# A change to a kernel

A Trainium2 kernel in raw Bass. Each change is traced through the code before it is run; then its result is given, and at the end why.

## The inputs

From the reference program:

~~~python
D_MODEL = 2048
BATCH = 1
SEQ = 1024
DEPTH = 1
DEC_BATCH = 1
DEC_SEQ = 64
PAST_LEN = 128
CHUNK = 64
D_SSM = D_MODEL // 2
D_ATT = D_MODEL // 2
D_INNER = D_SSM + D_ATT
SSM_GROUP = 16
N_GROUPS = D_SSM // SSM_GROUP
STATE_DIM = 64
HEAD_DIM = 128
N_HEADS = D_ATT // HEAD_DIM
Q_BLOCK = 128
D_PROJ = 2 * D_SSM + 4 * D_ATT + N_HEADS
EPS = 1e-6
F_BIAS_INIT = 3.0
DT_MIN = 0.001
DT_MAX = 0.1
kernel_name = "hymba_s5_fox_streaming_encoder"
~~~

The reference program's inputs, by name, type and shape:

~~~text
x_prompt: float32 [1, 1024, 2048]
x_sample: float32 [1, 64, 2048]
cache_k: float32 [1, 1, 128, 8, 128]
cache_v: float32 [1, 1, 128, 8, 128]
cache_logf: float32 [1, 1, 128, 8]
state_ssm_re: float32 [1, 1, 64, 64]
state_ssm_im: float32 [1, 1, 64, 64]
norm_gain: float32 [1, 2048]
w_in: float32 [1, 2048, 6152]
b_f: float32 [1, 8]
q_norm_gain: float32 [1, 128]
k_norm_gain: float32 [1, 128]
ssm_log_dt: float32 [1, 64]
ssm_a_re: float32 [1, 64, 64]
ssm_a_im: float32 [1, 64, 64]
ssm_b_re: float32 [1, 64, 64, 16]
ssm_b_im: float32 [1, 64, 64, 16]
ssm_c_re: float32 [1, 64, 16, 64]
ssm_c_im: float32 [1, 64, 16, 64]
ssm_d: float32 [1, 64, 16]
w_glu: float32 [1, 1024, 1024]
b_glu: float32 [1, 1024]
ssm_out_norm: float32 [1, 1024]
att_out_norm: float32 [1, 1024]
w_out: float32 [1, 2048, 2048]
~~~

## The kernel

This version passes the check below. Parts that the changes do not touch are left out, as marked.

~~~python
import math
from contextlib import ExitStack
import concourse.bass as bass
import concourse.mybir as mybir
D_MODEL, SEQ, DEC, PAST = 2048, 1024, 64, 128
D_SSM = D_ATT = 1024
NH, HD = 8, 128
NG, GC, NP = 64, 16, 64
D_PROJ = 2 * D_SSM + 4 * D_ATT + NH
EPS = 1e-6
P = 128
TOK = SEQ + DEC
KT = D_MODEL // P
TT = SEQ // P + 1
L = 8
NB = SEQ // L
NBS = DEC // L
SC = NB + 1 + NBS
HC = SC + 1
RAW, SPL = 4, 2
PIECE = 2
NLV = 7
AR, AI, WR, WI, MG, H0 = 0, 9, 18, 25, 32, 33
NPR = 35
PKW = NPR * 4 + 4 * 4 * GC + 1
COLS = ((0, 512), (512, 512), (1024, 64))
MAGIC = 12582912.0
NEG = -1e30
def build_kernel(nc, x_prompt, x_sample, cache_k, cache_v, cache_logf, state_ssm_re, state_ssm_im,
                 norm_gain, w_in, b_f, q_norm_gain, k_norm_gain, ssm_log_dt, ssm_a_re, ssm_a_im,
                 ssm_b_re, ssm_b_im, ssm_c_re, ssm_c_im, ssm_d, w_glu, b_glu,
                 ssm_out_norm, att_out_norm, w_out,
                 y_prompt, y_sample, k_prompt, v_prompt, logf_prompt, hre_prompt, him_prompt,
                 k_sample, v_sample, logf_sample, hre_sample, him_sample):
    f32, r32, bf16, i32 = mybir.dt.float32, mybir.dt.float32r, mybir.dt.bfloat16, mybir.dt.int32
    ALU, ACT, AX = mybir.AluOpType, mybir.ActivationFunctionType, mybir.AxisListType
    ds = bass.ds
    V, S, G, T = nc.vector, nc.scalar, nc.gpsimd, nc.tensor
    ctx = ExitStack()
    sems, phase = {}, [0]
    def sem(name):
        if name not in sems:
            sems[name] = nc.alloc_semaphore(name=f"{name}_{phase[0]}")
        return sems[name]
    def stand(eng, name):
        eng.sem_inc(sem("stand_" + name), 1)
    def free_semaphores():
        nc.clear_and_free_semaphores(list(sems.values()))
        nc.all_engine_barrier()
        sems.clear()
        phase[0] += 1
    def pool_of(stack):
        def sb(name, shape, dt=f32):
            return stack.enter_context(nc.sbuf_tensor(name, shape, dt))
        return sb
    class Order:
        def __init__(self, eng, name):
            self.eng, self.sem, self.base, self.n = eng, sem(name), 0, 0
        def step(self, ins):
            ins.then_inc(self.sem, 1)
            self.n += 1
            return self.base + self.n
        def then(self, ins):
            self.eng.wait_ge(self.sem, self.step(ins))
        def enter(self, it, per):
            self.start, self.per = self.n, per
            self.base = it * per
        def leave(self, count):
            assert self.n - self.start == self.per, ("steps", self.sem, self.n - self.start, self.per)
            self.base, self.n = 0, self.start + self.per * count
    def scratch(name, shape):
        return nc.dram_tensor(name, shape, f32).ap()
# ... lines 73 to 84 left out
    with ctx:
# ... lines 86 to 92 left out
        epsc = sb("epsc", [P, 1])
        wraw = sb("wraw", [P, RAW, PIECE, P])
        whi = sb("whi", [P, SPL, PIECE, P], r32)
        wlo = sb("wlo", [P, SPL, PIECE, P], r32)
        GB = ctx.enter_context(nc.psum_tensor("GB", [P, 3 * 512], f32))
        TB = ctx.enter_context(nc.psum_tensor("TB", [P, 5 * 512], f32))
        class Weights:
            def __init__(self, tag, view, xh, xl):
                self.view, self.xh, self.xl, self.tag = view, xh, xl, tag
                self.w_in = [sem(f"{tag}_w_in{i}") for i in range(RAW)]
                self.hi, self.lo, self.mm = sem(f"{tag}_w_hi"), sem(f"{tag}_w_lo"), sem(f"{tag}_w_mm")
            def load(self, eng, m, s, col, k):
                eng.wait_ge(self.lo, m + 1)
                eng.dma_start(wraw[:, s % RAW], self.view[:, k:k + PIECE, ds(col, P)]).then_inc(self.w_in[s % RAW], 16)
            def split_hi(self, m, s, loads):
                S.wait_ge(self.w_in[s % RAW], 16 * loads)
                S.wait_ge(self.mm, m + 1)
                S.copy(whi[:, s % SPL], wraw[:, s % RAW]).then_inc(self.hi, 1)
            def split_lo(self, m, s):
                V.wait_ge(self.hi, m + 1)
                V.tensor_tensor(wlo[:, s % SPL], wraw[:, s % RAW], whi[:, s % SPL].bitcast(f32),
                                ALU.subtract).then_inc(self.lo, 1)
            def multiply(self, m, s, k, first, last, bank=GB):
                T.wait_ge(self.lo, m + 1 + RAW)
                for kk in range(PIECE):
                    for w, x in ((whi, self.xh), (whi, self.xl), (wlo, self.xh)):
                        for b, (c, n) in enumerate(COLS):
                            ins = T.matmul(bank[:, c:c + n], w[:, s % SPL, kk], x[:, k + kk, c:c + n],
                                           start=first and kk == 0 and w is whi and x is self.xh,
                                           stop=last and kk == PIECE - 1 and w is wlo)
                ins.then_inc(self.mm, 1)
            def multiplied(self, m):
                return m + 1 + SPL
            def credit(self, which):
                if which == "pe":
                    T.sem_inc(self.mm, SPL)
                else:
                    V.sem_inc(self.lo, RAW)
        xs_stack = ctx.enter_context(ExitStack())
        XH = xs_stack.enter_context(nc.sbuf_tensor("XH", [P, KT, TOK], r32))
        XL = xs_stack.enter_context(nc.sbuf_tensor("XL", [P, KT, TOK], r32))
        with ExitStack() as st:
            sbp = pool_of(st)
            xt = sbp("xt", [P, 2, D_MODEL])
            gain = sbp("gain", [P, D_MODEL])
            junk = sbp("junk", [P, 1])
            ssq = sbp("ssq", [P, TT, 3])
            vin = sbp("vin", [34, P])
            pin = sbp("pin", [32, 5, P])
            ldt = sbp("ldt", [32, 2])
            cin = sbp("cin", [P, 8, P])
            braw = sbp("braw", [P, 2, 512])
            prm = sbp("prm", [P, 5, 32])
            dtt = sbp("dtt", [P, 32])
            ath = sbp("ath", [P, 2, 32])
            arg = sbp("arg", [P, 14, 32])
            trg = sbp("trg", [P, 2, 14, 32])
            wk = sbp("wk", [P, 2, 14 * 32])
            mag = sbp("mag", [P, 9, 32])
            wki = sbp("wki", [P, 256], i32)
            cf = sbp("cf", [P, 8, 32])
            tmpb = wraw[:].rearrange("p a b c -> p (a b c)").rearrange("p (i n) -> p i n", i=2)
            pk = sbp("pk", [P, 8, PKW])
            ld_x = [sem("ld_x0"), sem("ld_x1")]
            ld_gain, ld_par, ld_c, st_pk = sem("ld_gain"), sem("ld_par"), sem("ld_c"), sem("st_pk")
            ident_done, par_t, par_ev = sem("ident_done"), sem("par_t"), sem("par_ev")
            sq_done, xs_done, x_t, x_hi, x_lo = (sem(n) for n in ("sq_done", "xs_done", "x_t", "x_hi", "x_lo"))
            sqrt_done, ssq_v, trg_in, trg_sin, c_t, pk_done = (
                sem(n) for n in ("sqrt_done", "ssq_v", "trg_in", "trg_sin", "c_t", "pk_done"))
            rows = [P] * (TT - 1) + [DEC]
            def pkv(row, n=1):
                return pk[:, :, 4 * row:4 * (row + n)].rearrange("p j (n q) -> p n j q", q=4)
            block = ctx.enter_context(ExitStack())
            with nc.Block() as block:
                @block.sync
                def _(sp):
                    def row128(a):
                        return a.rearrange("o (r p) -> (o r) p", p=P)
                    sp.dma_start(xt[:, 0], x_prompt[0, 0:P]).then_inc(ld_x[0], 16)
                    sp.dma_start(gain[:], norm_gain[0:1, :].to_broadcast([P, D_MODEL])).then_inc(ld_gain, 16)
                    for i, a in enumerate((ssm_a_re, ssm_a_im, state_ssm_re, state_ssm_im)):
                        a = a[0, 0] if len(a.shape) == 4 else a[0]
                        i = i if i < 2 else i + 1
                        sp.dma_start(pin[:, i].rearrange("r (g p) -> r g p", g=2),
                                     a.rearrange("(r g) p -> r g p", g=2)).then_inc(ld_par, 16)
                    sp.dma_start(ldt[:], ssm_log_dt[0].rearrange("(r g) -> r g", g=2)).then_inc(ld_par, 16)
                    sp.dma_start(vin[0:8], ssm_d[0].rearrange("(r g) c -> r (g c)", g=8)).then_inc(ld_par, 16)
                    sp.dma_start(vin[8:16], row128(b_glu)).then_inc(ld_par, 16)
                    sp.dma_start(vin[16:24], row128(ssm_out_norm)).then_inc(ld_par, 16)
                    sp.dma_start(vin[24:32], row128(att_out_norm)).then_inc(ld_par, 16)
                    sp.dma_start(vin[32:33], q_norm_gain).then_inc(ld_par, 16)
                    sp.dma_start(vin[33:34], k_norm_gain).then_inc(ld_par, 16)
                    for i, a in enumerate((ssm_c_re, ssm_c_im)):
                        for q in range(4):
                            for g in range(2):
                                src = a[0].rearrange("(q r g) c p -> q g r c p", q=4, g=2)[q, g]
                                sp.dma_start(cin[:, 4 * i + q, g * NP:(g + 1) * NP],
                                             src).then_inc(ld_c, 16)
                    for i, a in enumerate((ssm_b_re, ssm_b_im)):
                        for g in range(2):
                            sp.dma_start(braw[g * NP:(g + 1) * NP, i].rearrange("p (r c) -> p r c", c=GC),
                                         a[0].rearrange("(r g) p c -> g p r c", g=2)[g]).then_inc(ld_c, 16)
                    for m in range(1, TT):
# ... lines 196 to 217 left out
                def _(act):
                    act.wait_ge(ident_done, 2)
                    o = Order(act, "act_order")
                    def x_square(m):
                        act.wait_ge(ld_x[m % 2], 16 * (m // 2 + 1))
                        n = rows[m]
                        for h in range(2):
                            last = S.activation(GB[0:n, 0:1024], xt[0:n, m % 2, 1024 * h:1024 * (h + 1)], ACT.Square,
                                                accum_out=ssq[0:n, m, h:h + 1])
                            if h == 0:
                                o.then(last)
                        last.then_inc(sq_done, 1)
                        act.wait_ge(ssq_v, m + 1)
                        S.activation(ssq[0:n, m, 2:3], ssq[0:n, m, 0:1], ACT.Sqrt).then_inc(sqrt_done, 1)
                    def x_split(m):
                        n = rows[m]
                        for b in range(4):
                            act.wait_ge(x_t, 4 * m + b + 1)
                            S.copy(XH[:, 4 * b:4 * b + 4, m * P:m * P + n],
                                   TB[:, b * 512:(b + 1) * 512].rearrange("p (k t) -> p k t", k=4)[:, :, 0:n]
                                   ).then_inc(x_hi, 1)
# ... lines 239 to 248 left out
                def _(pe):
# ... lines 250 to 257 left out
                    def tiles(m):
                        n = rows[m]
                        pe.wait_ge(xs_done, m + 1)
                        for b in range(4):
                            if m:
                                pe.wait_ge(x_lo, 4 * (m - 1) + b + 1)
                            for k in range(4):
                                c = b * 512 + k * P
                                ins = T.transpose(TB[:, c:c + n], xt[0:n, m % 2, (4 * b + k) * P:(4 * b + k + 1) * P],
                                                  ident[0:n, 0:n])
                            ins.then_inc(x_t, 1)
                    for m in range(TT):
                        tiles(m)
                        if m == 0:
                            pe.wait_ge(ld_c, 16 * 20)
                            for i in range(8):
                                if i == 4:
                                    pe.wait_ge(par_ev, 3)
                                elif i == 0:
                                    pe.wait_ge(par_ev, 2)
                                ins = T.transpose(TB[:, 4 * 512 + (i % 4) * P:4 * 512 + (i % 4 + 1) * P], cin[:, i], ident[:])
                                if i % 4 == 3:
                                    ins.then_inc(c_t, 1)
                @block.vector
                def _(dve):
                    o = Order(dve, "dve_order")
                    dt_bc = sem("dt_bc")
                    def x_scale(m):
                        n = rows[m]
                        dve.wait_ge(sq_done, m + 1)
                        o.then(V.tensor_tensor(ssq[0:n, m, 0:1], ssq[0:n, m, 0:1], ssq[0:n, m, 1:2], ALU.add))
                        V.tensor_scalar(ssq[0:n, m, 0:1], ssq[0:n, m, 0:1], 1.0 / D_MODEL, EPS, ALU.mult, ALU.add
                                        ).then_inc(ssq_v, 1)
                        dve.wait_ge(sqrt_done, m + 1)
                        v, y, t = ssq[0:n, m, 0:1], ssq[0:n, m, 1:2], ssq[0:n, m, 2:3]
                        o.then(V.reciprocal(y, t))
                        o.then(V.tensor_tensor(t, y, y, ALU.mult))
                        o.then(V.scalar_tensor_tensor(t, t, -0.5, v, ALU.mult, ALU.mult))
                        o.then(V.scalar_tensor_tensor(y, t, 1.5, y, ALU.add, ALU.mult))
                        if m == 0:
                            dve.wait_ge(ld_gain, 16)
                        V.scalar_tensor_tensor(xt[0:n, m % 2], xt[0:n, m % 2], ssq[0:n, m, 1:2], gain[0:n],
                                               ALU.mult, ALU.mult).then_inc(xs_done, 1)
                    def x_rest(m):
                        n = rows[m]
                        for b in range(4):
                            dve.wait_ge(x_hi, 4 * m + b + 1)
                            tb = TB[:, b * 512:(b + 1) * 512].rearrange("p (k t) -> p k t", k=4)[:, :, 0:n]
                            V.tensor_tensor(XL[:, 4 * b:4 * b + 4, m * P:m * P + n], tb,
                                            XH[:, 4 * b:4 * b + 4, m * P:m * P + n].bitcast(f32),
                                            ALU.subtract).then_inc(x_lo, 1)
                    def exp_poly(out, x, n):
                        t, r = wk[:, 0, 0:n], wk[:, 1, 0:n]
                        o.then(V.tensor_scalar(x, x, -87.0, 88.0, ALU.max, ALU.min))
                        o.then(V.tensor_scalar(t, x, 1.0 / math.log(2.0), MAGIC, ALU.mult, ALU.add))
                        o.then(V.tensor_scalar(t, t, -MAGIC, None, ALU.add))
                        o.then(V.scalar_tensor_tensor(r, t, -0.693359375, x, ALU.mult, ALU.add))
                        o.then(V.scalar_tensor_tensor(r, t, 2.12194440e-4, r, ALU.mult, ALU.add))
                        o.then(V.tensor_scalar(out, r, 1.0 / 5040, None, ALU.mult))
                        for c in (1.0 / 720, 1.0 / 120, 1.0 / 24, 1.0 / 6, 0.5, 1.0):
                            o.then(V.scalar_tensor_tensor(out, out, c, r, ALU.add, ALU.mult))
                        o.then(V.tensor_scalar(out, out, 1.0, None, ALU.add))
                        o.then(V.tensor_scalar(wki[:, 0:n], t, 127.0, 8388608.0, ALU.add, ALU.mult))
                        o.then(V.tensor_tensor(out, out, wki[:, 0:n].bitcast(f32), ALU.mult))
# ... lines 322 to 336 left out
                    V.tensor_copy(cre, TB[:, 4 * 512:5 * 512].rearrange("p (j c) -> p j c", j=8)).then_inc(par_ev, 1)
                    dve.wait_ge(c_t, 2)
                    o.then(V.tensor_copy(cim, TB[:, 4 * 512:5 * 512].rearrange("p (j c) -> p j c", j=8)))
                    x_scale(2)
                    x_rest(1)
                    exp_poly(dtt[:], prm[:, 2], 32)
                    o.then(V.tensor_tensor(ath[:], prm[:, 0:2], dtt[:].unsqueeze(1).to_broadcast([P, 2, 32]), ALU.mult))
                    for k in range(14):
                        f = float(k + 1) if k < 8 else float(L << (k - 7))
                        last = o.step(V.tensor_scalar(arg[:, k], ath[:, 1], f, None, ALU.mult))
                    dve.wait_ge(o.sem, last)
                    argf = arg[:].rearrange("p a b -> p (a b)")
                    C1, C2, C3 = 6.28125, 1.9350051879882812e-3, 3.0199159819567e-7
                    for i, quarter in ((0, 0.25), (1, 0.0)):
                        t = wk[:, i]
                        r = trg[:, i].rearrange("p a b -> p (a b)")
                        o.then(V.tensor_scalar(t, argf, 1.0 / (2 * math.pi), quarter, ALU.mult, ALU.add))
                        o.then(V.tensor_scalar(t, t, MAGIC, None, ALU.add))
                        o.then(V.tensor_scalar(t, t, -MAGIC, None, ALU.add))
                        o.then(V.scalar_tensor_tensor(r, t, -C1, argf, ALU.mult, ALU.add))
                        o.then(V.scalar_tensor_tensor(r, t, -C2, r, ALU.mult, ALU.add))
                        o.then(V.scalar_tensor_tensor(r, t, -C3, r, ALU.mult, ALU.add))
                        if quarter:
                            o.then(V.tensor_scalar(r, r, math.pi / 2, None, ALU.add))
                        ins = V.tensor_scalar(r, r, -3.1415925, 3.1415925, ALU.max, ALU.min)
                        if quarter:
                            o.then(ins)
                        else:
                            ins.then_inc(trg_in, 1)
                    dve.wait_ge(trg_in, 1)
                    x_scale(3)
                    x_rest(2)
                    for k in range(8):
                        last = o.step(V.tensor_scalar(mag[:, k + 1], ath[:, 0], float(k + 1), None, ALU.mult))
                    dve.wait_ge(o.sem, last)
                    xm = tmpb[:, 0, 0:256]
                    o.then(V.tensor_copy(xm, mag[:, 1:9].rearrange("p a b -> p (a b)")))
                    exp_poly(mag[:, 1:9].rearrange("p a b -> p (a b)"), xm, 256)
                    x_scale(4)
                    x_rest(3)
                    dve.wait_ge(trg_sin, 1)
                    o.then(V.memset(pkv(AR), 1.0))
                    o.then(V.memset(pkv(AI), 0.0))
                    def as_jq(a):
                        return a.rearrange("p n (j q) -> p n j q", q=4)
                    for k in range(8):
                        V.tensor_tensor(pkv(AR + 1 + k), as_jq(mag[:, k + 1:k + 2]), as_jq(trg[:, 0, k:k + 1]), ALU.mult)
                        last = o.step(V.tensor_tensor(pkv(AI + 1 + k), as_jq(mag[:, k + 1:k + 2]),
                                                      as_jq(trg[:, 1, k:k + 1]), ALU.mult))
                    for lv in range(NLV):
                        o.step(V.tensor_copy(pkv(WR + lv), as_jq(trg[:, 0, 7 + lv:8 + lv])))
                        o.step(V.tensor_scalar(pkv(WI + lv), as_jq(trg[:, 1, 7 + lv:8 + lv]), -1.0, None, ALU.mult))
                    o.step(V.tensor_copy(pkv(MG), as_jq(mag[:, 8:9])))
                    o.step(V.tensor_copy(pkv(H0), as_jq(prm[:, 3:4])))
                    last = o.step(V.tensor_copy(pkv(H0 + 1), as_jq(prm[:, 4:5])))
                    dve.wait_ge(o.sem, last)
                    dve.wait_ge(par_ev, 2)
                    o.then(V.tensor_copy(pk[:, :, PKW - 1], vec[:, 0:8]))
                    ar, ai = prm[:, 0], prm[:, 1]
                    nr, ni, den, t1 = cf[:, 0], cf[:, 1], cf[:, 2], cf[:, 3]
                    jq = lambda a: a.rearrange("p (j q) -> p j q", q=4)
                    o.then(V.tensor_scalar(jq(nr), pkv(AR + 1)[:, 0], -1.0, None, ALU.add))
                    o.then(V.tensor_copy(jq(ni), pkv(AI + 1)[:, 0]))
                    o.then(V.tensor_tensor(den, ar, ar, ALU.mult))
                    o.then(V.tensor_tensor(t1, ai, ai, ALU.mult))
                    o.then(V.tensor_tensor(den, den, t1, ALU.add))
                    o.then(V.reciprocal(den, den))
                    for i, (a, b, op) in enumerate(((nr, ni, ALU.add), (ni, nr, ALU.subtract))):
                        c = cf[:, 4 + i]
                        o.then(V.tensor_tensor(c, a, ar, ALU.mult))
                        o.then(V.tensor_tensor(t1, b, ai, ALU.mult))
                        o.then(V.tensor_tensor(c, c, t1, op))
                        o.then(V.tensor_tensor(c, c, den, ALU.mult))
                    x_scale(5)
                    x_rest(4)
                    dve.wait_ge(ld_c, 16 * 20)
                    v3 = lambda a: a.rearrange("p (r c) -> p r c", c=GC)
                    for i, op in ((0, ALU.subtract), (1, ALU.add)):
                        c0 = cf[:, 4].unsqueeze(2).to_broadcast([P, 32, GC])
                        c1 = cf[:, 5].unsqueeze(2).to_broadcast([P, 32, GC])
                        o.then(V.tensor_tensor(v3(tmpb[:, 0]), v3(braw[:, i]), c0, ALU.mult))
                        o.then(V.tensor_tensor(v3(tmpb[:, 1]), v3(braw[:, 1 - i]), c1, ALU.mult))
                        out = pk[:, :, NPR * 4 + 64 * i:NPR * 4 + 64 * (i + 1)]
                        ins = V.tensor_tensor(out, tmpb[:, 0].rearrange("p (j c) -> p j c", j=8),
                                              tmpb[:, 1].rearrange("p (j c) -> p j c", j=8), op)
                        if i == 0:
                            o.then(ins)
                        else:
                            ins.then_inc(pk_done, 1)
                    for m in range(5, TT):
                        if m + 1 < TT:
                            x_scale(m + 1)
                        x_rest(m)
        with ExitStack() as st:
            sbp = pool_of(st)
            U = sbp("U", [P, 8 * SC])
            Ug = U[:].rearrange("p (g c) -> p g c", c=SC)
            UZ = sbp("UZ", [P, TOK])
            UC = sbp("UC", [P, 1024])
            UCS = sbp("UCS", [P, 1024])
            SS = sbp("SS", [P, 2, 4 * SC])
            M1 = sbp("M1", [P, 2, 4 * SC])
            M2 = sbp("M2", [P, 2, 4 * SC])
            TR = sbp("TR", [P, 2, 4, SC])
            DC = sbp("DC", [P, 4, SC])
            H = sbp("H", [P, 8, HC])
            LS = sbp("LS", [P, 8, P])
            Q = sbp("Q", [P, 8, 9 * GC])
            MT = sbp("MT", [P, 8, P])
            KS = sbp("KS", [P, P])
            PJ = sbp("PJ", [P, PKW])
            BD = sbp("BD", [P, 8, 2 * GC])
            FB = sbp("FB", [P, 16])
            FS = sbp("FS", [16, P])
            flat = lambda a: a.rearrange("p a b -> p (a b)")
            GR = flat(M1[:])[:, 0:1024].rearrange("p (a q r c) -> p a q r c", a=2, q=4, r=L)
            GT = flat(SS[:])[:, 0:1024].rearrange("p (a q r c) -> p a q r c", a=2, q=4, r=L)
            Y = flat(SS[:]).rearrange("p (g c) -> p g c", c=SC)
            row = lambda r, n=1: PJ[:, 4 * r:4 * (r + n)].rearrange("p (n q) -> p n q", q=4)
            bc_ = lambda i: PJ[:, NPR * 4 + 64 * i:NPR * 4 + 64 * (i + 1)].rearrange("p (q c) -> p q c", c=GC)
            W = Weights("ssm", w_in_v, XH, XL)
            NPC = 2 * KT // PIECE
# ... lines 459 to 464 left out
            with nc.Block() as block:
                @block.sync
                def _(sp):
                    with sp.Fori(0, 8) as j:
                        for s in range(NPC):
                            col = j * P + (0 if s < NPC // 2 else D_SSM)
                            W.load(sp, j * NPC + s, s, col, PIECE * (s % (NPC // 2)))
                    for s in range(SPL):
                        W.load(sp, 8 * NPC + s, s, 0, 0)
                @block.scalar
                def _(act):
                    act.wait_ge(e["zero_done"], 1)
                    act.dma_start(kpad_s[:, 0:112], UC[:, 0:112]).then_inc(e["kpad_out"], 16)
                    for s in range(SPL):
                        W.split_hi(s, s, 1)
                    with act.Fori(0, 8) as j:
                        for s in range(NPC):
                            m = s + SPL
                            if s == 0:
                                act.wait_ge(e["g_ready"], j)
# ... lines 485 to 489 left out
                                act.dma_start(PJ[:], pk_s[:, ds(j * PKW, PKW)]).then_inc(e["pj_in"], 16)
                            W.split_hi(j * NPC + m, m, j * (NPC // RAW) + m // RAW + 1)
                            if s == 7:
                                act.wait_ge(W.mm, W.multiplied(j * NPC + s))
                                act.wait_ge(e["zg_out"], 16 * j)
                                S.copy(UZ[:, 0:512], GB[:, 0:512])
                                S.copy(UZ[:, SEQ:TOK], GB[:, SEQ:TOK]).then_inc(e["ga"], 1)
                                act.wait_ge(e["ls_mm"], j + 1)
                                S.copy(LS[:, 0:4], TB[:, 0:512].rearrange("p (a b) -> p a b", a=4)).then_inc(e["ls_act"], 1)
# ... lines 499 to 535 left out
                            if s == 15:
                                act.wait_ge(W.mm, W.multiplied(j * NPC + s))
                                S.activation(U[:, 0:TOK], GB[:, 0:TOK], ACT.Silu).then_inc(e["ga"], 1)
                                act.wait_ge(e["ga"], 2 * j + 2)
                                act.dma_start(zs_s[ds(j * P, P), :], U[:, 0:TOK]).then_inc(e["zs_out"], 16)
# ... lines 541 to 556 left out
                    act.wait_ge(e["fin_out"], 64 * 8)
                    act.wait_ge(W.w_in[0], 16 * (8 * NPC // RAW + 1))
                    act.wait_ge(W.w_in[1], 16 * (8 * NPC // RAW + 1))
                @block.vector
                def _(dve):
# ... lines 562 to 565 left out
                    dve.wait_ge(e["zero_done"], 3)
                    dve.sem_inc(W.lo, RAW)
                    for s in range(SPL):
                        W.split_lo(s, s)
                    with dve.Fori(0, 8) as j:
                        o.enter(j, 4)
                        for s in range(NPC):
                            m = s + SPL
                            W.split_lo(j * NPC + m, m)
                            if s == 0:
# ... lines 576 to 598 left out
                            if s == 7:
                                dve.wait_ge(W.mm, W.multiplied(j * NPC + s))
                                dve.wait_ge(e["zg_out"], 16 * j)
                                V.tensor_copy(UZ[:, 512:SEQ], GB[:, 512:SEQ]).then_inc(e["gd"], 1)
                                dve.wait_ge(e["ls_mm"], j + 1)
                                V.tensor_copy(LS[:, 4:8], TB[:, 512:1024].rearrange("p (a b) -> p a b", a=4)).then_inc(e["ls_dve"], 1)
# ... lines 605 to 662 left out
                def _(pool):
                    o = Order(pool, "pool_ssm")
                    PO = 32
# ... lines 666 to 715 left out
                def _(pe):
# ... lines 717 to 719 left out
                    with pe.Fori(0, 8) as j:
                        for s in range(NPC):
                            if s == 0:
                                pe.wait_ge(e["ga"], 2 * j)
                            if s == 8:
                                pe.wait_ge(e["ga"], 2 * j + 1)
                                pe.wait_ge(e["gd"], j + 1)
                            k = PIECE * (s % 8)
                            W.multiply(j * NPC + s, s, k, k == 0, k == KT - PIECE)
                            if s == 7:
                                pe.wait_ge(e["g_ready"], j + 1)
# ... lines 731 to 798 left out
        CT = SEQ + PAST + DEC
        with ExitStack() as st:
            sbp = pool_of(st)
            wf = sbp("wf", [P, KT, NH])
            WF = sbp("WF", [P, KT, P], r32)
# ... lines 804 to 815 left out
            with nc.Block() as block:
                @block.sync
                def _(sp):
                    sp.dma_start(wf[:], w_in_v[:, :, D_PROJ - NH:D_PROJ]).then_inc(e["in"], 16)
                    sp.dma_start(bf[:], b_f.rearrange("o h -> h o")).then_inc(e["in"], 16)
                    sp.dma_start(cl[:], cache_logf[0, 0]).then_inc(e["in"], 16)
                    sp.wait_ge(e["t_ev"], 2)
                    sp.dma_start(logf_prompt[0, 0].rearrange("(m p) h -> p m h", p=P), lt[:, 0:TT - 1]).then_inc(e["out"], 16)
                    sp.dma_start(logf_sample[0, 0], lt[0:DEC, TT - 1]).then_inc(e["out"], 16)
                    sp.wait_ge(e["neg"], 1)
                    sp.dma_start(nc_s, ncum[:]).then_inc(e["out"], 16)
                    sp.wait_ge(e["out"], 48)
                @block.scalar
                def _(act):
                    act.wait_ge(e["zero"], 1)
                    act.wait_ge(e["in"], 48)
                    S.copy(WF[:, :, 0:NH], wf[:]).then_inc(e["hi"], 1)
                    act.wait_ge(e["fn"], 1)
                    S.activation(fe[:], fl[:], ACT.Exp).then_inc(e["ex"], 1)
                    act.wait_ge(e["e1"], 1)
                    S.activation(fe[:], fe[:], ACT.Ln).then_inc(e["ln"], 1)
                @block.vector
                def _(dve):
# ... lines 839 to 842 left out
                    dve.wait_ge(e["mm"], 1)
                    V.tensor_copy(fl[:], GB[32:32 + NH, 0:TOK]).then_inc(e["fl"], 1)
                    dve.wait_ge(e["fl"], 1)
                    V.scalar_tensor_tensor(fx[:], GB[0:NH, 0:TOK], bf[:], fl[:], ALU.add, ALU.add).then_inc(e["x"], 1)
                    dve.wait_ge(e["x"], 1)
                    V.scalar_tensor_tensor(fl[:], fx[:], -1.0, fx[:], ALU.mult, ALU.min).then_inc(e["fn"], 1)
# ... lines 849 to 863 left out
                def _(pe):
                    pe.wait_ge(e["lo"], 1)
                    for k in range(KT):
                        for x in (XH, XL):
                            for c, n in COLS:
                                ins = T.matmul(GB[:, c:c + n], WF[:, k], x[:, k, c:c + n],
                                               start=k == 0 and x is XH, stop=k == KT - 1 and x is XL)
                    ins.then_inc(e["mm"], 1)
# ... lines 872 to 878 left out
        with ExitStack() as st:
            sbp = pool_of(st)
            QR, KR, VR, ZR = (sbp(n, [P, TOK]) for n in ("QR", "KR", "VR", "ZR"))
            QN, KN = sbp("QN", [P, TOK]), sbp("KN", [P, TOK])
            VT = sbp("VT", [P, TT, P])
            KO = sbp("KO", [P, TT, P])
            SQ = sbp("SQ", [P, TOK])
            NCB = sbp("NCB", [P, CT])
            PR = sbp("PR", [P, SEQ])
            PT = sbp("PT", [P, SEQ])
            CK, CV, KPT = sbp("CK", [PAST, P]), sbp("CV", [PAST, P]), sbp("KPT", [P, PAST])
            SQA = sbp("SQA", [P, TOK])
            qg = sbp("qg", [P, 1])
            mx, nmx, rsum, rrec = (sbp(n, [P, 1]) for n in ("mx", "nmx", "rsum", "rrec"))
            W = Weights("att", w_in_v, XH, XL)
            NPC = 4 * KT // PIECE
            NR = 9
# ... lines 896 to 900 left out
            REC = 8
            RW = TOK // REC
            def keys(i):
                return (P * (i + 1), P) if i < NR - 1 else (PAST + DEC, DEC)
            with nc.Block() as block:
                @block.sync
                def _(sp):
                    with sp.Fori(0, NH) as h:
                        for s in range(NPC):
                            col = h * P + 2 * D_SSM + D_ATT * (s // 8)
                            W.load(sp, h * NPC + s, s, col, PIECE * (s % 8))
                    for s in range(SPL):
                        W.load(sp, NH * NPC + s, s, 0, 0)
                @block.gpsimd
                def _(pool):
# ... lines 916 to 956 left out
                def _(act):
                    for s in range(SPL):
                        W.split_hi(s, s, 1)
                    def part(h, gemm, att, ha):
                        for s in range(NPC):
                            if gemm:
                                m = s + SPL
                                W.split_hi(h * NPC + m, m, h * (NPC // RAW) + m // RAW + 1)
                            if att and s == 1:
                                act.wait_ge(e["kpt_mm"], ha + 1)
# ... lines 967 to 982 left out
                            if gemm and s in (7, 15, 23):
# ... lines 984 to 988 left out
                                if s == 7 and att:
                                    act.wait_ge(e["qn"], h)
                                S.copy(raw[:, 0:512], GB[:, 0:512])
                                S.copy(raw[:, SEQ:TOK], GB[:, SEQ:TOK]).then_inc(e["ga"], 1)
                            if gemm and s in sq_at:
                                w, raw = sq_at[s]
# ... lines 995 to 1018 left out
                            if gemm and s == 31:
                                act.wait_ge(W.mm, W.multiplied(h * NPC + s))
                                if att:
                                    act.wait_ge(e["y_out"], 16 * h)
                                S.activation(ZR[:], GB[:, 0:TOK], ACT.Silu).then_inc(e["ga"], 1)
                                act.wait_ge(e["v_mm"], h + 1)
                                act.wait_ge(e["v_out"], 32 * h)
# ... lines 1026 to 1032 left out
                def _(dve):
                    V.tensor_scalar(qg[:], vec[:, 32:33], HD ** -0.5, None, ALU.mult).then_inc(e["qg"], 1)
                    dve.sem_inc(W.lo, RAW)
                    dve.wait_ge(e["qg"], 1)
                    for s in range(SPL):
                        W.split_lo(s, s)
                    o = Order(dve, "dve_att")
                    def part(h, gemm, att, ha):
                        for s in range(NPC):
                            if gemm:
                                m = s + SPL
                                W.split_lo(h * NPC + m, m)
                            if att and s % 3 == 0 and 1 <= s // 3 <= NR:
# ... lines 1046 to 1071 left out
                            if gemm and s in (7, 15, 23):
                                dve.wait_ge(W.mm, W.multiplied(h * NPC + s))
                                raw = {7: QR, 15: KR, 23: VR}[s]
                                if s == 7 and att:
                                    dve.wait_ge(e["qn"], h)
                                V.tensor_copy(raw[:, 512:SEQ], GB[:, 512:SEQ]).then_inc(e["gd"], 1)
                            for w, first in ((0, 9), (1, 20)):
                                if gemm and first <= s < first + REC:
# ... lines 1080 to 1102 left out
                def _(pe):
                    W.credit("pe")
                    def part(h, gemm, att, ha):
                        for s in range(NPC):
                            if gemm:
                                if s % 8 == 0:
                                    pe.wait_ge(e["ga"], 4 * h + s // 8)
                                    pe.wait_ge(e["gd"], 3 * h + s // 8)
                                k = PIECE * (s % 8)
                                W.multiply(h * NPC + s, s, k, k == 0, k == KT - PIECE)
                            if gemm and s in (9, 21):
                                pe.wait_ge(e["rt"], 2 * h + s // 9)
                            if att and s % 3 == 0 and 1 <= s // 3 <= NR:
# ... lines 1116 to 1122 left out
                                O = TB[:, 4 * 512:4 * 512 + n]
# ... lines 1124 to 1206 left out
        KG = D_SSM // P
        with ExitStack() as st:
            sbp = pool_of(st)
            ZH, ZL = sbp("ZH", [P, KG, TOK], r32), sbp("ZL", [P, KG, TOK], r32)
# ... lines 1211 to 1214 left out
            SQS = sbp("SQS", [P, TOK])
            W = Weights("glu", w_glu_v, ZH, ZL)
            NPC = KG // PIECE
            names = ("zf", "zhi", "zlo", "zs0", "zs1", "sig", "y1", "y", "sq", "sqs", "y_out0", "y_out1", "sqs_out", "init")
            e = {n: sem("glu_" + n) for n in names}
            with nc.Block() as block:
                @block.sync
                def _(sp):
                    zin = [sem(f"glu_zin{k}") for k in range(KG)]
                    for k in range(KG):
                        sp.dma_start(zf[:, k], zg_s[k * P:(k + 1) * P, :]).then_inc(zin[k], 16)
                    for n in range(KG):
                        for s in range(NPC):
                            W.load(sp, n * NPC + s, n * NPC + s, n * P, PIECE * s)
                def finish_glu(pool, n):
                    pool.wait_ge(e["y"], n + 1)
                    pool.dma_start(ys_s[n * P:(n + 1) * P, :], yc[:, n % 2]).then_inc(e[f"y_out{n % 2}"], 16)
                    pool.wait_ge(e["sq"], n + 1)
                    G.tensor_tensor(SQS[:], SQS[:], sqc[:], ALU.add).then_inc(e["sqs"], 1)
                    pool.wait_ge(e["sqs"], n + 1)
# ... lines 1235 to 1250 left out
                def _(act):
                    zin = [sem(f"glu_zin{k}") for k in range(KG)]
                    for s in range(SPL):
                        W.split_hi(s, s, 1)
                    for k in range(KG):
                        act.wait_ge(zin[k], 16)
                        S.copy(ZH[:, k], zf[:, k]).then_inc(e["zhi"], 1)
                    for n in range(KG):
                        for s in range(NPC):
                            m = n * NPC + s + SPL
                            if m < KG * NPC:
                                W.split_hi(m, m, m // RAW + 1)
                        act.wait_ge(W.mm, W.multiplied(n * NPC + NPC - 1))
                        if n >= 2:
                            act.wait_ge(e[f"y_out{n % 2}"], 16 * (n // 2))
                        S.activation(yc[:, n % 2], (GB, TB)[n % 2][:, 0:TOK], ACT.Sigmoid, bias=vec[:, 8 + n:9 + n]).then_inc(e["sig"], 1)
                        act.wait_ge(e["y"], n + 1)
                        if n:
# ... lines 1269 to 1271 left out
                def _(dve):
                    dve.sem_inc(W.lo, RAW)
                    for s in range(SPL):
                        W.split_lo(s, s)
                    for k in range(KG):
                        dve.wait_ge(e["zhi"], k + 1)
                        V.tensor_tensor(ZL[:, k], zf[:, k], ZH[:, k].bitcast(f32), ALU.subtract).then_inc(e["zlo"], 1)
                    for n in range(KG):
                        for s in range(NPC):
                            m = n * NPC + s + SPL
                            if m < KG * NPC:
                                W.split_lo(m, m)
                        dve.wait_ge(e["sig"], n + 1)
                        V.tensor_tensor(yc[:, n % 2], yc[:, n % 2], zf[:, n], ALU.mult).then_inc(e["y1"], 1)
                        dve.wait_ge(e["y1"], n + 1)
                        dve.wait_ge(e[f"zs{n % 2}"], 16 * (n // 2 + 1))
                        V.tensor_tensor(yc[:, n % 2], yc[:, n % 2], zsc[:, n % 2], ALU.mult).then_inc(e["y"], 1)
                @block.tensor
                def _(pe):
                    W.credit("pe")
                    for n in range(KG):
                        if n >= 2:
                            pe.wait_ge(e["sig"], n - 1)
                        for s in range(NPC):
                            if n == 0:
                                pe.wait_ge(e["zlo"], PIECE * (s + 1))
                            W.multiply(n * NPC + s, n * NPC + s, PIECE * s, s == 0, s == NPC - 1, (GB, TB)[n % 2])
        with ExitStack() as st:
            sbp = pool_of(st)
            YH, YL = sbp("YH", [P, KT, TOK], r32), sbp("YL", [P, KT, TOK], r32)
            sqb = sbp("sqb", [P, 2, TOK])
            yf = sbp("yf", [P, 3, TOK])
            OT = sbp("OT", [P, TOK])
            XO = sbp("XO", [P, 2, TT, P])
            W = Weights("out", w_out_v, YH, YL)
            NPC = KT // PIECE
            NCH = D_MODEL // P
            names = ("sq_in", "ss", "rt", "rr", "sc", "yhi", "ylo", "ga", "gd", "t_mm", "add", "x_in0", "x_in1", "o_out0", "o_out1")
            e = {n: sem("out_" + n) for n in names}
            with nc.Block() as block:
                @block.sync
                def _(sp):
                    yin = [sem(f"out_yin{k}") for k in range(3)]
                    sp.dma_start(sqb[:, 0], sqs_s).then_inc(e["sq_in"], 16)
                    sp.dma_start(sqb[:, 1], sqa_s).then_inc(e["sq_in"], 16)
                    for k in range(KT):
                        if k >= 3:
                            sp.wait_ge(e["ylo"], k - 2)
                        src = (ys_s if k < KG else ya_s)[(k % KG) * P:(k % KG + 1) * P, :]
                        sp.dma_start(yf[:, k % 3], src).then_inc(yin[k % 3], 16)
                        if k < RAW:
                            W.load(sp, k, k, 0, PIECE * k)
                    for m in range(RAW, NPC):
                        W.load(sp, m, m, 0, PIECE * m)
                    with sp.Fori(1, D_MODEL // P) as n:
                        for s in range(NPC):
                            W.load(sp, n * NPC + s, s, n * P, PIECE * s)
                    for s in range(SPL):
                        W.load(sp, (D_MODEL // P) * NPC + s, s, 0, 0)
                @block.gpsimd
                def _(pool):
                    def residual(n, b, first, turn):
                        if not first:
                            pool.wait_ge(e[f"o_out{b}"], 32 * turn)
                            stand(pool, "pool")
                        pool.dma_start(XO[:, b, 0:TT - 1], x_prompt[0].rearrange("(m p) n -> p m n", p=P)[:, :, ds(n * P, P)]
                                       ).then_inc(e[f"x_in{b}"], 16)
                        pool.dma_start(XO[0:DEC, b, TT - 1], x_sample[0][:, ds(n * P, P)]).then_inc(e[f"x_in{b}"], 16)
                    def store(n, b):
                        pool.wait_ge(e["add"], 2 * n + 2)
                        stand(pool, "pool")
                        pool.dma_start(y_prompt[0].rearrange("(m p) n -> p m n", p=P)[:, :, ds(n * P, P)], XO[:, b, 0:TT - 1]
                                       ).then_inc(e[f"o_out{b}"], 16)
                        pool.dma_start(y_sample[0][:, ds(n * P, P)], XO[0:DEC, b, TT - 1]).then_inc(e[f"o_out{b}"], 16)
                    residual(0, 0, True, 0)
                    residual(1, 1, True, 0)
                    with pool.Fori(0, NCH // 2 - 1) as i:
                        for b in range(2):
                            store(2 * i + b, b)
                            residual(2 * i + b + 2, b, False, i + 1)
                    for b in range(2):
                        store(NCH - 2 + b, b)
                    for b in range(2):
                        pool.wait_ge(e[f"o_out{b}"], 32 * (NCH // 2))
                @block.scalar
                def _(act):
                    yin = [sem(f"out_yin{k}") for k in range(3)]
                    for w in range(2):
                        act.wait_ge(e["ss"], w + 1)
                        S.activation(sqb[:, w], (GB, TB)[w][:, 0:TOK], ACT.Sqrt, bias=epsc[:], scale=1.0 / D_SSM).then_inc(e["rt"], 1)
                    for s in range(SPL):
                        W.split_hi(s, s, 1)
                    for k in range(KT):
                        act.wait_ge(e["sc"], k + 1)
                        S.copy(YH[:, k], yf[:, k % 3]).then_inc(e["yhi"], 1)
                    def part(n, gemm, tr):
                        for s in range(NPC):
                            if gemm:
                                m = s + SPL
                                W.split_hi(n * NPC + m, m, n * (NPC // RAW) + m // RAW + 1)
                            if gemm and s == NPC - 1:
                                act.wait_ge(W.mm, W.multiplied(n * NPC + s))
                                if tr:
                                    act.wait_ge(e["t_mm"], n)
                                S.copy(OT[:, 0:512], GB[:, 0:512])
                                S.copy(OT[:, SEQ:TOK], GB[:, SEQ:TOK]).then_inc(e["ga"], 1)
                    part(0, True, False)
                    with act.Fori(1, NCH) as n:
                        part(n, True, True)
                @block.vector
                def _(dve):
                    dve.sem_inc(W.lo, RAW)
                    for w in range(2):
                        dve.wait_ge(e["rt"], w + 1)
                        V.reciprocal(sqb[:, w], sqb[:, w]).then_inc(e["rr"], 1)
                    for s in range(SPL):
                        W.split_lo(s, s)
                    dve.wait_ge(e["rr"], 2)
                    yin = [sem(f"out_yin{k}") for k in range(3)]
                    def scale(k):
                        dve.wait_ge(yin[k % 3], 16 * (k // 3 + 1))
                        V.scalar_tensor_tensor(yf[:, k % 3], yf[:, k % 3], vec[:, 16 + k:17 + k], sqb[:, k // KG],
                                               ALU.mult, ALU.mult).then_inc(e["sc"], 1)
# ... lines 1395 to 1400 left out
                    def part(n, gemm, tr, b, turn):
                        for s in range(NPC):
                            if gemm:
                                m = s + SPL
                                W.split_lo(n * NPC + m, m)
                            if tr and s == 1:
# ... lines 1407 to 1412 left out
                            if gemm and s == NPC - 1:
                                dve.wait_ge(W.mm, W.multiplied(n * NPC + s))
                                if tr:
                                    dve.wait_ge(e["t_mm"], n)
                                V.tensor_copy(OT[:, 512:SEQ], GB[:, 512:SEQ]).then_inc(e["gd"], 1)
                    part(0, True, False, 0, 0)
                    part(1, True, True, 0, 1)
# ... lines 1420 to 1424 left out
                def _(pe):
                    W.credit("pe")
                    pe.wait_ge(e["sq_in"], 32)
                    for w, bank in ((0, GB), (1, TB)):
                        for c, n in COLS:
                            ins = T.matmul(bank[:, c:c + n], ones[:], sqb[:, w, c:c + n], start=True, stop=True)
                        ins.then_inc(e["ss"], 1)
                    def part(n, gemm, tr):
                        for s in range(NPC):
                            if gemm:
# ... lines 1435 to 1440 left out
                                if not tr:
                                    pe.wait_ge(e["ylo"], PIECE * (s + 1))
                                W.multiply(n * NPC + s, s, PIECE * s, s == 0, s == NPC - 1)
                            if tr and s == 0:
                                pe.wait_ge(e["ga"], n)
# ... lines 1446 to 1455 left out
_INS = ["x_prompt", "x_sample", "cache_k", "cache_v", "cache_logf", "state_ssm_re", "state_ssm_im",
# ... lines 1457 to 1459 left out
_OUTS = [("y_prompt", (1, SEQ, D_MODEL)), ("y_sample", (1, DEC, D_MODEL)),
# ... lines 1461 to 1464 left out
def kernel(**inputs):
# ... lines 1466 to 1471 left out
    for name in _INS:
        a = _np.ascontiguousarray(inputs[name])
        arrays[f"in_{name}"] = a
        args.append(nc.dram_tensor(f"in_{name}", a.shape, _mybir.dt.from_np(a.dtype), kind="ExternalInput").ap())
    for name, shape in _OUTS:
        args.append(nc.dram_tensor(f"out_{name}", shape, _mybir.dt.float32, kind="ExternalOutput").ap())
# ... lines 1478 to 1481 left out
~~~

## The check

Each version is built for the chip and then run in the instruction-level simulator with its race detector on. The run must end, and the outputs must be finite and agree with the reference within bounds. A version can fail by a data race, a semaphore race, a deadlock, NaN or inf, wrong values, a read of memory that it has not written, or a refusal by the build. The simulator fills memory that was never written with NaN and refuses most reads of bytes that still belong to an earlier tile.

## Change 1, to the kernel above

~~~diff
--- before.py
+++ after.py
@@ -17,7 +17,7 @@
 NBS = DEC // L
 SC = NB + 1 + NBS
 HC = SC + 1
-RAW, SPL = 4, 2
+RAW, SPL = 4, 4
 PIECE = 2
 NLV = 7
 AR, AI, WR, WI, MG, H0 = 0, 9, 18, 25, 32, 33
@@ -140,7 +140,7 @@
             vin = sbp("vin", [34, P])
             pin = sbp("pin", [32, 5, P])
             ldt = sbp("ldt", [32, 2])
-            cin = sbp("cin", [P, 8, P])
+            cin = wraw[:].rearrange("p a b c -> p (a b c)").rearrange("p (i n) -> p i n", i=8)
             braw = sbp("braw", [P, 2, 512])
             prm = sbp("prm", [P, 5, 32])
             dtt = sbp("dtt", [P, 32])
@@ -151,7 +151,7 @@
             mag = sbp("mag", [P, 9, 32])
             wki = sbp("wki", [P, 256], i32)
             cf = sbp("cf", [P, 8, 32])
-            tmpb = wraw[:].rearrange("p a b c -> p (a b c)").rearrange("p (i n) -> p i n", i=2)
+            tmpb = (GB[:, 1024:1536], wk[:].rearrange("p a b -> p (a b)")[:, 0:512])
             pk = sbp("pk", [P, 8, PKW])
             ld_x = [sem("ld_x0"), sem("ld_x1")]
             ld_gain, ld_par, ld_c, st_pk = sem("ld_gain"), sem("ld_par"), sem("ld_c"), sem("st_pk")
@@ -369,7 +369,7 @@
                     for k in range(8):
                         last = o.step(V.tensor_scalar(mag[:, k + 1], ath[:, 0], float(k + 1), None, ALU.mult))
                     dve.wait_ge(o.sem, last)
-                    xm = tmpb[:, 0, 0:256]
+                    xm = tmpb[0][:, 0:256]
                     o.then(V.tensor_copy(xm, mag[:, 1:9].rearrange("p a b -> p (a b)")))
                     exp_poly(mag[:, 1:9].rearrange("p a b -> p (a b)"), xm, 256)
                     x_scale(4)
@@ -414,11 +414,11 @@
                     for i, op in ((0, ALU.subtract), (1, ALU.add)):
                         c0 = cf[:, 4].unsqueeze(2).to_broadcast([P, 32, GC])
                         c1 = cf[:, 5].unsqueeze(2).to_broadcast([P, 32, GC])
-                        o.then(V.tensor_tensor(v3(tmpb[:, 0]), v3(braw[:, i]), c0, ALU.mult))
-                        o.then(V.tensor_tensor(v3(tmpb[:, 1]), v3(braw[:, 1 - i]), c1, ALU.mult))
+                        o.then(V.tensor_tensor(v3(tmpb[0]), v3(braw[:, i]), c0, ALU.mult))
+                        o.then(V.tensor_tensor(v3(tmpb[1]), v3(braw[:, 1 - i]), c1, ALU.mult))
                         out = pk[:, :, NPR * 4 + 64 * i:NPR * 4 + 64 * (i + 1)]
-                        ins = V.tensor_tensor(out, tmpb[:, 0].rearrange("p (j c) -> p j c", j=8),
-                                              tmpb[:, 1].rearrange("p (j c) -> p j c", j=8), op)
+                        ins = V.tensor_tensor(out, tmpb[0].rearrange("p (j c) -> p j c", j=8),
+                                              tmpb[1].rearrange("p (j c) -> p j c", j=8), op)
                         if i == 0:
                             o.then(ins)
                         else:
~~~

### Trace

1. The diff in order.
 - `RAW, SPL = 4, 4`: `whi` and `wlo` go from 2 to 4 slots. Every `range(SPL)` loop, `m = s + SPL`, `s % SPL`, `multiplied` and the PE credit change.
 - `cin`: no longer its own buffer, now a view of `wraw` as 8 x 128.
 - `tmpb`: a pair, `GB[:, 1024:1536]` (third bank of GB) and the first 512 floats of `wk`.
 - `xm = tmpb[0][:, 0:256]`: the scratch of the 256-wide `exp_poly` is in PSUM.
 - B-coefficient loop: the same three operations on the new pair.

2. Space. `whi` and `wlo` are each 4·2·128·4 = 4096 B per partition, so +4096 B together in every phase.
 - First phase: `cin` gives back 8·128·4 = 4096 B, net zero.
 - Attention phase: XH and XL 139264; QR, KR, VR, ZR 17408; QN, KN 8704; VT, KO 9216; SQ 4352; NCB 1216·4 = 4864; PR, PT 8192; CK, CV, KPT 1536; SQA 4352; five one-column tiles 20. That is 197908. Adding `wraw`, `whi`, `wlo` (12288) gives 210196, `epsc` 4 more. `ident`, `ones` and `vec` are allocated in unprinted lines; at 512, 512 and 136 B the sum would be 211360, against about 208 KiB.
 - SSM phase: its tiles sum to 57572, plus 139264 and 12288 = 209124, about 210288 with the same constants.
 Both fit as far as printed, but the total cannot be fully formed.

3. Does the `wraw` view of `cin` collide with anything? Writers: the SP `ld_c` DMAs of the first block. Readers: the eight transposes behind `pe.wait_ge(ld_c, 16 * 20)`; the count is 16 for C plus 4 for B, so 20. The old tmpb writes to `wraw` are gone. The weight loads belong to later blocks. The view covers exactly 4·2·128 = 1024 = 8·128 floats, so size and first write are both accounted for.

4. Is `GB[:, 1024:1536]` free? ACT's `x_square` writes `GB[0:n, 0:1024]`, banks 0 and 1. The temporary is bank 2, and printed transposes go to TB. Lines 250 to 257 on PE are left out and may use GB, so that part is undecided. Within DVE, `xm` is written by `o.then(V.tensor_copy(xm, ...))` before `exp_poly` reads it. Each operation has one PSUM tensor input: `scalar_tensor_tensor(r, t, ..., x)` has `t` in `wk`, and the closing subtract takes `tmpb[0]` from PSUM and `tmpb[1]` from SBUF. That respects the limit of one PSUM tensor input per VectorE instruction in the Trainium skill's PSUM page. Writes are fp32, 4 bytes wide.

5. Does `wk` hold live data when `tmpb[1]` is written? Its uses are `exp_poly` and the range reduction, each ended by `o.then` or the `trg_in` wait. The last `exp_poly` (256 wide) comes before `x_scale(4)`; the B loop comes after `x_scale(5)`. `wk` has 896 floats and 512 are taken. No overlap in time.

6. Steady pipeline with SPL = 4. Credit puts `mm` at 4; `split_hi(m)` waits `mm >= m + 1`, so piece 4 waits for 5, meaning multiply 0 finished, the last user of slot 0. A middle piece, 20, waits for 21: multiply 16, same slot. `load(m)` waits `lo >= m + 1` with credit 4: load 4 needs split_lo(0). NPC is 16, 32, 4 and 8, all multiples of 4, so local `s % 4` agrees with the global slot.

7. Tail of the SSM phase. SP issues four extra loads, 128 to 131. ACT ends by waiting only on `w_in[0]` and `w_in[1]`; are slots 2 and 3 left in flight? At j = 7, s = 15, m = 19: `split_hi` waits `w_in[3] >= 16 * (28 + 4 + 1)` = 528, and slot 2 likewise at s = 14. They are consumed in the loop.

8. Prologues. In SSM and attention, SP issues loads 0 to 3 on the credit of 4 alone. In GLU the `zf` DMAs ahead of the loads carry no waits, and loads 0 to 3 again need only the credit. ACT's four `split_hi(s, s, 1)` can all finish there.

9. The output phase mixes loads with other work on SP:
 `if k >= 3: sp.wait_ge(e["ylo"], k - 2)`, then the `yf` DMA, then `if k < RAW: W.load(sp, k, k, 0, PIECE * k)`.
 - k = 0, 1, 2: no ylo wait; loads 0, 1, 2 go out.
 - k = 3: `ylo >= 1` stands in front of load 3.
 Can ACT get past its prologue without load 3? ACT runs `for s in range(SPL): W.split_hi(s, s, 1)` before `for k in range(KT): ... S.copy(YH[:, k], ...)`. With s = 3 it waits `w_in[3] >= 16`. Only load 3 raises this phase's `out_w_in3` for the first time.

10. Who raises `ylo`? The producing lines, 1395 to 1400, are left out, but they stand after DVE's own prologue. DVE runs `split_lo(0)` to `split_lo(3)` before `scale` is even defined; `split_lo(3)` waits `hi >= 4`, reached only when ACT's `split_hi(3)` completes. No printed line before that point raises `ylo`. PE and GpSimd code shown there does not raise it either: PE waits on `ylo` before multiplying.

11. The cycle: SP at k = 3 waits for ylo = 1; `ylo` comes from DVE after `split_lo(3)`; that needs `hi` = 4 from ACT; ACT needs `w_in[3]` = 16; load 3 sits behind SP's wait. With SPL = 2 the prologue needed only loads 0 and 1, issued at k = 0 and 1, so ACT and DVE went on to the Y pieces. The cycle involves no timing and closes on every schedule.

12. Weighing. The first-phase aliases trace clean where printed; the unseen PE lines and the small space margin are residual risks only. The output phase has a certain circular wait, caused by the longer prologue. The expected result is a deadlock at `sp.wait_ge(e["ylo"], 1)` together with ACT's wait on `w_in[3]`.

Verdict before the run: it deadlocks (chance of passing: 3 in 100).

### Result

The version deadlocked.

~~~text
DeadlockException: Deadlock detected!
simulate(): machine quiescent with 6 timeline(s) still parked — deadlock:
  Core 0: SP waits for DVE, DVE waits for ACT, ACT waits for SP.
  The program has branches, so an instruction said to be still to come may never run.
  Core 0: SP is stuck at I-6649 (DMACopy, kernel.py:1321): out_ylo_2 (Sem142) is 0 and must be >= 1. DVE I-7001 (TensorTensor, kernel.py:1400) would add 1, but comes 4 instructions after I-6994, where DVE is stuck; 15 more instructions would add to it.
  Core 0: DVE is stuck at I-6994 (TensorTensor, kernel.py:113): out_w_hi_2 (Sem133) is 3 and must be >= 4. ACT I-6857 (TensorCopy, kernel.py:110) would add 1, but comes 1 instruction after I-6856, where ACT is stuck; 16 more instructions would add to it.
  Core 0: ACT is stuck at I-6856 (EventSemaphore, just before kernel.py:110): out_w_in3_2 (Sem132) is 0 and must be >= 16. SP I-6651 (DMACopy, kernel.py:106) would add 16, but comes 1 instruction after I-6649, where SP is stuck; 4 more instructions would add to it.
  Core 0: PL is stuck at I-6783 (EventSemaphore, just before kernel.py:1343): out_add_2 (Sem146) is 0 and must be >= 2. DVE I-7084 (TensorTensor, kernel.py:1409) would add 1, but comes 46 instructions after I-6994, where DVE is stuck; 7 more instructions would add to it.
  Core 0: PE is stuck at I-7220 (EventSemaphore, just before kernel.py:120): out_ylo_2 (Sem142) is 0 and must be >= 2. DVE I-7001 (TensorTensor, kernel.py:1400) would add 1, but comes 4 instructions after I-6994, where DVE is stuck; 15 more instructions would add to it.
~~~

## Trying a fix

Steps 9 to 11 found this fault: SP waits on `out_ylo_2` (0, needs 1), DVE on `out_w_hi_2` (3, needs 4), ACT on `out_w_in3_2` (0, needs 16). Load 3 must precede SP's first `ylo` wait; its own `lo` wait for 4 is met by credit.

~~~diff
--- before.py
+++ after.py
@@ -1316,10 +1316,10 @@
                     sp.dma_start(sqb[:, 1], sqa_s).then_inc(e["sq_in"], 16)
                     for k in range(KT):
+                        if k < RAW:
+                            W.load(sp, k, k, 0, PIECE * k)
                         if k >= 3:
                             sp.wait_ge(e["ylo"], k - 2)
                         src = (ys_s if k < KG else ya_s)[(k % KG) * P:(k % KG + 1) * P, :]
                         sp.dma_start(yf[:, k % 3], src).then_inc(yin[k % 3], 16)
-                        if k < RAW:
-                            W.load(sp, k, k, 0, PIECE * k)
                     for m in range(RAW, NPC):
                         W.load(sp, m, m, 0, PIECE * m)
~~~

Loads 0 to 3 now need only DVE's opening credit of 4, so the four splits finish and DVE can go on to raise `ylo`. The `yf` reuse wait is unchanged, and no buffer or count grows. Later, `split_hi` of piece s + 4 waits for multiply s, and the four tail loads are consumed in the last iteration. The remaining risk is left-out code that assumes two slots, or wrong values from the aliases, seen only at the end; both look small. Chance of passing: 92 in 100.

The patched version passed the check.

The run confirms that the patch cures the cycle and that the rest of the check passes; the patched version was not run on a chip. Every wait stays and none is added. Each of the four loads is issued ahead of the `yf` DMA of its round, and load 3 also ahead of the first `ylo` wait, so the change is kept in full. The fourth split in the ACT and DVE prologues could instead be moved behind the first Y piece; that was not tried, and it rests on DVE's left-out lines.

## Why change 1 failed

The deciding rule comes from the code: a queue cannot wait for work that depends on its own later instruction. The order of SP's lines was the same before the change. There `SPL` = 2 protected it, because the prologues needed only pieces whose loads SP issues before its first `ylo` wait.

A chip would hang as well; the Trainium skill's "Debugging Trainium Hangs" page names unsatisfiable semaphore waits as a cause of hangs.

The trace in hindsight. The forecast before the first run was right, and steps 9 to 11 decided it. Step 10 relied on left-out lines for the `ylo` producer; I-7001, 4 instructions after I-6994, confirms it.

Step 4 is false in "Each operation has one PSUM tensor input": the two products read `braw` and `cf` and have none, and the copy into `xm` reads `mag` and has none either. The true bound is at most one. The closing operation there is a subtract only for `i` = 0; for `i` = 1 it is an add, with the same operands.

Step 2 assumed its sizes for `ident`, `ones` and `vec`; the built program settles that space sufficed. The doubt over GB's third bank in step 4 is settled for the check by the patched version, which keeps both aliases and passes.

To carry over. When a prologue is deepened by raising a slot count, check in every phase that its extra pieces are loaded before the loading queue first waits on anything produced after that prologue.
